# A change to a kernel

A Trainium2 kernel in raw Bass. Each change is traced through the code before it is run; then its result is given, and at the end why.

## The inputs

From the reference program:

~~~python
D_MODEL = 1024
BATCH = 1
SEQ = 512
DEPTH = 2
HEAD_DIM = 64
EPS = 1e-6
NEG_INF = -1e30
A_HEADS = 8
A_BRANCHES = ((128, 1), (512, 4), (2048, 16))
T5_BUCKETS = 32
T5_MAX_DIST = 1024
B_HEADS = 8
B_Q_RANK = 768
B_KV_RANK = 256
B_NOPE = 64
B_ROPE = 32
B_V = 64
ROPE_BASE = 10000.0
ATTN_BLOCK = 128
C_GROUPS = 8
C_GROUP_W = 64
C_CHUNK = 128
C_WIDTH = C_GROUPS * C_GROUP_W
D_HEADS = 8
GRID_W = 64
NA_ROWS = 8
NA_COLS = 16
FFN_HIDDEN = -(-8 * D_MODEL // (3 * 256)) * 256
A_WIDTH = A_HEADS * HEAD_DIM
D_WIDTH = D_HEADS * HEAD_DIM
EVEN_IN = 3 * A_WIDTH + B_Q_RANK + B_KV_RANK + B_ROPE
EVEN_MIX = A_WIDTH + B_HEADS * B_V
ODD_IN = 2 * C_WIDTH + 3 * D_WIDTH
ODD_MIX = C_WIDTH + D_WIDTH
N_EVEN = (DEPTH + 1) // 2
N_ODD = DEPTH // 2
DEPTH_2 = 1
HEAD_SIZE = 64
D_RWKV = D_MODEL
N_HEADS_RWKV = D_RWKV // HEAD_SIZE
DECAY_RANK = 64
AAA_RANK = 64
GATE_RANK = 128
VRES_RANK = 32
D_CONV = D_MODEL
CONV_WIDTH = 31
D_FF = 4 * D_MODEL
RMS_EPS = 1e-6
LN_EPS = 1e-5
DEPTH_3 = 1
def setup_inputs(seed=0):
    out = dict(first_inputs(seed))
    for name, value in second_inputs(seed + 1).items():
        if name != "x":
            out[name + "_2"] = value
    for name, value in third_inputs(seed + 2).items():
        if name != "x":
            out[name + "_3"] = value
    return out
def setup_inputs(seed=0):
    import zlib
    import numpy as np
    out = dict(_drawn_inputs(seed))
    spreads = {}
    factors = {'w_decay_up_2': 5.265,
     'k_k_2': 2.712,
     'gn_gain_2': 4.637,
     'gn_bias_2': 8.0,
     'conv_b_2': 8.0,
     'conv_ln_gain_2': 4.426,
     'conv_ln_bias_2': 8.0,
     'rel_bias_3': 6.65,
     'norm_mix_g_3': 3.576,
     'm_conv_w_3': 3.237,
     'm_conv_b_3': 200.0,
     'm_norm_g_3': 27.861,
     'da_lambda_3': 8.0,
     'da_norm_g_3': 25.915,
     'norm_ffn_g_3': 4.461,
     'ffn_conv_b_3': 4.79,
     'norm_ple_g_3': 200.0,
     'w_ple_gate_3': 28.744,
     'norm_final_g_3': 24.369,
     'p_3': 8.0,
     'w_ple_3': 8.0}
    for name, (base, spread) in spreads.items():
        noise = np.random.default_rng([zlib.crc32(name.encode()), seed]).standard_normal(out[name].shape)
        drawn = base * np.exp(spread * noise) if base else spread * noise
        out[name] = __import__('jax').numpy.asarray(drawn.astype(out[name].dtype))
    for name, factor in factors.items():
        out[name] = (out[name] * factor).astype(out[name].dtype)
    return out
~~~

## The kernel

This version passes the check below. Parts that the changes do not touch are left out, as marked.

~~~python
import math
from contextlib import ExitStack
import numpy as np
import concourse.bass as bass
from concourse import mybir
F32 = mybir.dt.float32
F32R = mybir.dt.float32r
ACT = mybir.ActivationFunctionType
ALU = mybir.AluOpType
AX = mybir.AxisListType.X
P = 128
S = 512
ST = S // P
D = 1024
DT = D // P
HD = 64
SLAB = 4096
# ... lines 18 to 23 left out
NEG = -1e30
LCH = 64
# ... lines 26 to 29 left out
    def __init__(self, nc, ctx, name, step=1, credit=8):
        self.sem = ctx.enter_context(nc.semaphore(name))
        self.step, self.credit = step, credit
        self.base = credit * step
    def done(self, n):
        return (n + 1) * self.step + self.base
    def freed(self, n, depth):
        return (n + 1 - depth) * self.step + self.base
    def advance(self, n):
        self.base += n * self.step
# ... lines 40 to 50 left out
def constants():
# ... lines 52 to 57 left out
    out["c_logtimes"] = np.tile(np.where(times > 0, np.log(np.maximum(times, 1)), NEG).astype(f), (8, 1))
    out["c_causal_d"] = np.tile(np.where(d <= 0, 0, NEG).astype(f), (8, 1))
# ... lines 60 to 71 left out
    sq = [i == j, np.ones((P, P), bool), i + j == P - 1, same,
# ... lines 73 to 85 left out
SQ = dict(ident=0, ones=1, flip=2, headones=3)
NTOP = 4
MASK = dict(upper=0, upper_incl=1, lev0=2, lev1=3, lev2=4, lev3=5, lev4=6, lev5=7, lev0t=8, eye=9)
NMASK = 10
# ... lines 90 to 94 left out
VOFF, NVEC = {}, 0
for _n, _k in VECS:
    VOFF[_n] = NVEC
    NVEC += _k
def build(nc, a, out, scratch, stop=None):
# ... lines 100 to 106 stand in the diff
            return ctx.enter_context(nc.sbuf_tensor(name, shape, F32, allow_name_mangling=True))
        def sb_both(ctx, name, shape):
            with nc.sbuf_tensor(name + "_cut", shape, F32R, allow_name_mangling=True) as seen:
                pass
            return sb(ctx, name, shape), seen
        weights_here = [sem("weights_here0", 16), sem("weights_here1", 16)]
        tile_done = sem("tile_done")
        rounded = sem("rounded")
        cut = sem("cut")
        cut_acts = sem("cut_acts")
        act_took = sem("act_took")
        dve_took = sem("dve_took")
# ... lines 119 to 124 stand in the diff
        flipped = sem("flipped")
        rows_stored = sem("rows_stored", 16)
        grid_stored = sem("grid_stored", 16)
        stored = sem("stored", 16)
        squared = sem("squared")
        tail_sq = sem("tail_sq")
        tail_hi = sem("tail_hi")
        tail_sum = sem("tail_sum")
        scaled = sem("scaled")
        early_hi = sem("early_hi")
        summed = sem("summed")
        rooted = sem("rooted")
# ... lines 137 to 149 stand in the diff
        ada_prod = sem("ada_prod")
        ada_sum = sem("ada_sum")
        ada_red = sem("ada_red")
# ... lines 153 to 157 left out
        mq = {n: sem("mq_" + n, 16 if n == "table" else 1) for n in ("table", "sq", "sum", "lo", "stat", "root", "ready", "kpe")}
        gated = sem("gated")
        mp = {n: sem("mp_" + n, 16 if n in ("stored", "rows", "last_rows", "band") else 1) for n in
              ("hi", "lo", "made", "took", "pre", "log", "e4", "stored", "conv", "rows", "last_rows", "band", "bcol_t")}
        en = {n: sem("en_" + n) for n in ("turned", "p_t", "ple", "rounded", "cut", "stat", "root", "scaled", "sg", "sig", "xdone", "sq", "sum", "y", "col", "rcol",
                                          "out_act", "out_dve")}
        mx = {n: sem("mx_" + n, 16 if n in ("spilled", "back") else 1) for n in ("both", "stat", "root", "shaped", "hi", "lo", "rounded", "cut", "act", "dve", "glu", "prod", "own", "zsum", "mean",
                                          "centered", "sq", "sqsum", "var", "scaled", "silu", "xr", "lo_in", "partsum", "spilled", "lo_act", "back")}
        rk = {n: sem("rk_" + n) for n in ("kk", "k2", "rks", "keysq", "keysum", "ss", "rn", "made", "spread", "bonsum", "bon", "ba", "ba_took",
                                          "ab", "ab_sb", "yinit", "ka", "mk_took", "tr", "tr_sb", "c", "p", "p_sb", "yy", "y", "w", "w_sb",
                                          "u", "u_sb", "h", "h_sb", "y_out", "yc", "ysq", "var", "rstd", "yn", "turn", "out", "fin")}
        mg = dict(words=mq["table"], root=mq["root"], wt=en["turned"], wt_took=mp["took"], sub=mx["centered"], vn=en["scaled"], mixed=mixed,
                  gated=gated, turned=turned)
        with nc.Block() as block:
# ... lines 172 to 178 stand in the diff
        ring, ring_cut = sb_both(top, "ring", [P, 2, SLAB])
        ring_hi_f, ring_hi = sb_both(top, "ring_hi", [P, 2, SLAB])
        pool_words = ring_hi_f[:].rearrange("p s c -> p (s c)")
        work = sb(top, "work", [P, 4, S])
        sqsum, r_row = work[:, 2, :], work[:, 3, :]
        r_col = sb(top, "r_col", [P, ST])
        squares = sb(top, "squares", [P, NTOP, P])
        vecs = sb(top, "vecs", [P, NVEC])
        eps = sb(top, "eps", [P, 4])
        mod, c_act = sb(top, "mod", [P, 48]), sb(top, "c_act", [P, DT])
        gains = sb(top, "gains", [P, 4, DT])
        gain_m, gain_f, gain_fm, gain_23 = (gains[:, n, :] for n in range(4))
        ident, ones, headones = (squares[:, SQ[n], :] for n in ("ident", "ones", "headones"))
        bank = [top.enter_context(nc.psum_tensor(f"bank{i}", [P, S], F32)) for i in range(8)]
# ... lines 193 to 195 left out
        def projection(n, load, dmas=1):
            plan.append(dict(n=n, load=load, dmas=dmas, at=len(plan), s0=0, split=True, fresh=False, words=SLAB))
            return plan[-1]
        def follow(*fresh, plainly=(), from_zero=()):
            at = 0
            for g in plan:
                at = 0 if any(g is z for z in from_zero) else at
# ... lines 203 to 218 left out
        def issue(sp, g, j, idx):
            last = g["load"](sp, ring[:, idx[1], :], j, idx[1]) if g.get("by_slot") else g["load"](sp, ring[:, idx[1], :], j)
            for d in last:
                d.then_inc(weights_here[idx[1]].sem, 16)
        def run_ahead(sp, g, used, between=None):
# ... lines 224 to 231 left out
        def tail_on_act(act, n, gain, both=None):
            act.wait_ge(dve_took.sem, dve_took.done(n))
            if n >= 3:
                act.wait_ge(tail_sum.sem, tail_sum.done(n - 3))
            if both:
                act.activation(work[:, n % 2, :] if n else both["one"], x[:, n, :], ACT.Square)
                act.activation(both["tmp"][n % 2] if n else sqsum, x[:, n, :], ACT.Square, scale=both["gain"](n)).then_inc(tail_sq.sem, 1)
            else:
                act.activation(work[:, n % 2, :] if n else sqsum, x[:, n, :], ACT.Square).then_inc(tail_sq.sem, 1)
            if gain:
                act.activation(h_hi[:, n, :], x[:, n, :], ACT.Copy, scale=gain(n)).then_inc(tail_hi.sem, 1)
# ... lines 243 to 245 left out
        def tail_on_pool(pool, both=None):
            pool.wait_ge(tail_sq.sem, tail_sq.done(0))
            for n in range(1, DT):
                pool.wait_ge(tail_sq.sem, tail_sq.done(n))
                if both:
                    pool.tensor_tensor(both["one"], both["one"], work[:, n % 2, :], ALU.add)
                pool.tensor_tensor(sqsum, sqsum, both["tmp"][n % 2] if both else work[:, n % 2, :], ALU.add)
                pool.drain().then_inc(tail_sum.sem, 1)
# ... lines 254 to 269 left out
        def project(g, lo, hi=None, src=None, cut_here=(), scalar=None, vector=None, kts=None, group=1, tiles=None, mode="ch", cols=None,
# ... lines 271 to 276 left out
            n, s0 = g["n"], g["s0"]
# ... lines 278 to 311 left out
                dve.wait_ge(weights_here[slot].sem, weights_here[slot].done(g["dmas"] * (j // 2 + 1) - 1) + (0 if i is None else i * (16 * g["dmas"])))
# ... lines 313 to 406 left out
                dve.wait_ge(weights_here[slot].sem, weights_here[slot].done(g["dmas"] * used + nxt["dmas"] - 1))
# ... lines 408 to 574 left out
        def norm(src, n, gain, dst, eps_col=0, shift=None, tail=None):
# ... lines 576 to 619 left out
        def tok_to_ch(src, tiles, take, extra_act=None):
# ... lines 621 to 638 left out
        def load_stage(*pairs):
            with nc.Block() as block:
                @block.sync
                def _(sp):
                    for dst, src in pairs:
                        sp.dma_start(dst, src).then_inc(loaded.sem, 16)
                    sp.wait_ge(loaded.sem, loaded.done(len(pairs) - 1))
            loaded.advance(len(pairs))
# ... lines 647 to 672 left out
        def attention(pairs, rows, q_of, k_of, scale, v_of, vdim, store, band=None, ops=None, causal=False, wide=None, at=h, beneath=None, each_pair=None, act_extra=None, dve_extra=None):
# ... lines 674 to 836 left out
        g_ev_in = listed([ev_words(1536), ev_words(2048), ev_words(0), ev_words(512), ev_words(2560, 32), ev_words(1024), ukv_words(0), uq_words(0), ukv_words(1), uq_words(4)])
# ... lines 838 to 863 left out
        g_out2 = split_k(a["w_out_2"], [8, 8])
# ... lines 865 to 878 left out
        follow(g_ev_out, g_od_out, g_out2, g_gates3, plainly=(g_lora, g_end),
               from_zero=(g_out2,))
        htiles, hcut, hhi = ([b[:, k, :] for k in range(DT)] for b in (h, h_cut, h_hi))
        tab_a, tab_d, _, grid_rows, rows_m = scratch
        def spill(k):
            return bass.AP(tensor=tab_a.tensor, offset=k * P * (2 * S - 1) + 2 * S, ap=[[S, P], [1, S]])
        def toeplitz_rows(band, table, hd):
            return band[:, hd, :], bass.AP(tensor=table.tensor, offset=hd * P * (2 * S - 1), ap=[[1, P], [1, BAND]])
        lay0 = ExitStack()
        q_a, q_a_cut = sb_both(lay0, "q_a", [P, 4, S])
        k_a_, v_a, v_b = (sb(lay0, n_, [P, 4, S]) for n_ in ("k_a0", "v_a", "v_b"))
        c_qkv, c_qkv_cut = sb_both(lay0, "c_qkv", [P, 8, S])
        c_hi_f, c_hi = sb_both(lay0, "c_hi", [P, 8, S])
        o_tok = c_hi_f[:, 0:4, :]
        q_b, k_b = h[0:96, :, :], h_hi_f[0:96, :, :]
        band_raw = ring[:].rearrange("p s c -> p (s c)")[:, 0:8 * BAND].rearrange("p (h j) -> p h j", h=8)
# ... lines 895 to 914 stand in the diff
                    sp.dma_start(rpb[:, 48:79], a["od_rpb"].rearrange("h r c -> (h r) c")).then_inc(grid_stored.sem, 16)
                    sp.wait_ge(dve_half.sem, dve_half.done(3))
                    sp.dma_start(tab_a[:, 0, :], toep[:, 0, 0:2 * S - 1]).then_inc(rows_stored.sem, 16)
# ... lines 918 to 937 stand in the diff
                    dve.wait_ge(padded.sem, padded.done(5))
                    for n, heads in enumerate((8, 8, 4, 4)):
                        dve.wait_ge(turned.sem, turned.done(n))
                        cols = slice(n % 2 * S, n % 2 * S + S)
                        dve.tensor_tensor(toep[0:heads, n // 2, cols], bank[4 + n][0:heads, :], mask8[0:heads, n // 2, cols],
# ... lines 943 to 973 stand in the diff
            halves = [slice(0, SLAB // 2), slice(SLAB // 2, SLAB)]
            def on_act(act, i, u):
                if i == 2 and 2 <= u < 6:
                    src, lo, hi = tiles[u - 2]
                    act.activation(hi, src, ACT.Copy).then_inc(early_hi.sem, 1)
                if i == 3 and u in (0, 2):
                    if u == 0:
                        act.wait_ge(maxed.sem, maxed.done(3 * 8 - 1))
                        act.wait_ge(weights_here[slot].sem, weights_here[slot].done(0))
                    act.activation(ring_hi[:, slot, halves[u // 2]], ring[:, slot, halves[u // 2]], ACT.Copy).then_inc(early_hi.sem, 1)
            def on_dve(dve, i, u):
                if i == 2 and 3 <= u < 7:
                    src, lo, hi = tiles[u - 3]
                    dve.wait_ge(early_hi.sem, early_hi.done(u - 3))
                    dve.tensor_tensor(lo, src, hi.bitcast(F32), ALU.subtract)
                if i == 3 and u in (2, 4):
                    part = halves[u // 2 - 1]
                    dve.wait_ge(early_hi.sem, early_hi.done(3 + u // 2))
                    last = dve.tensor_tensor(ring_cut[:, slot, part], ring[:, slot, part], ring_hi[:, slot, part].bitcast(F32), ALU.subtract)
                    if u == 4:
                        last.then_inc(cut.sem, 1)
# ... lines 995 to 1002 left out
        def upright(band, heads, here, ops, add=None, raw=None):
            flat, n = band.rearrange("p h j -> p (h j)"), heads * 2
# ... lines 1005 to 1046 left out
        def ending(gain):
            BANKS, HALVES = 6, 2
            s0 = g_end["s0"]
            slot_of = lambda sl: (s0 + sl) % 2
            here = {0: 2, 1: 1, 2: 3}
            def until(eng, name, n):
                eng.wait_ge(en[name].sem, en[name].done(n))
# ... lines 1054 to 1086 left out
                            last.then_inc(en["turned"].sem, 1)
# ... lines 1088 to 1146 left out
                            act.activation(sq_last if n == DT - 1 else work[:, n % 2, :] if n else sqsum, x[:, n, :], ACT.Square).then_inc(en["sq"].sem, 1)
# ... lines 1148 to 1167 left out
                                dve.tensor_tensor(half(ring_cut, sl, c), half(ring, sl, c), half(ring_hi, sl, c).bitcast(F32), ALU.subtract).then_inc(en["cut"].sem, 1)
# ... lines 1169 to 1387 left out
        def copy_x(src, k):
            with nc.Block() as block:
                @block.vector
                def _(dve):
                    dve.tensor_copy(x[:, k, :], src)
        def rwkv(rkv, a_t, ld, gate):
            TURNS, LEV, G = S // LCH, 5, range(2)
            per = dict(kk=1, k2=1, rks=1, keysq=1, keysum=1, ss=1, rn=1, made=1, spread=1, bonsum=1, bon=1, ba=2, ba_took=2, ab=1,
                       ab_sb=1, yinit=1, ka=2, mk_took=2, tr=3, tr_sb=3, c=LEV, p=2 * LEV, p_sb=2 * LEV, yy=2 * LEV, y=2 * LEV, w=2, w_sb=2, u=2, u_sb=2,
                       h=2, h_sb=2, y_out=1, yc=1, ysq=1, var=1, rstd=1, yn=1, turn=1, out=1, fin=1)
            def until(eng, name, t, n=None):
# ... lines 1399 to 1426 stand in the diff
                def r_of(t):
                    return rkv[:, 0:DT, tok(t)]
# ... lines 1429 to 1457 left out
                with nc.Block() as block:
                    @block.tensor
                    def _(pe):
# ... lines 1461 to 1487 left out
                        def turned(to, src):
# ... lines 1489 to 1500 left out
                        for T in range(TURNS + 1):
                            t, new = T - 1, T < TURNS
# ... lines 1503 to 1565 left out
                                    last.then_inc(rk["yy"].sem, 1)
# ... lines 1567 to 1571 left out
                    def _(dve):
# ... lines 1573 to 1591 left out
                        def bonus(t):
                            until(dve, "bonsum", t)
                            until(dve, "fin", t - 3)
                            dve.tensor_tensor(bon[t % 3], by8(N), v_of(t), ALU.mult).then_inc(rk["bon"].sem, 1)
                        def center(t):
# ... lines 1597 to 1601 left out
                            dve.tensor_tensor(yc, by8(Y), wide(mean[:]), ALU.subtract).then_inc(rk["yc"].sem, 1)
# ... lines 1603 to 1619 left out
                        for T in range(TURNS + 1):
                            t, new, more = T - 1, T < TURNS, T + 1 < TURNS
                            ym = y_m[T % 2]
                            if new:
# ... lines 1624 to 1629 stand in the diff
                                dve.tensor_tensor(y_t, ab_sb, mask("lev0t"), ALU.mult)
                            if t >= 0:
                                for g in G:
                                    until(dve, "u", t, g)
                                    dve.tensor_copy(four(u_sb, g), by4(VV[g])).then_inc(rk["u_sb"].sem, 1)
                            if new:
                                dve.drain()
                                dve.tensor_tensor(ym, ym, eye8, ALU.add)
                                dve.tensor_tensor(y_t, y_t, eye8, ALU.add).then_inc(rk["yinit"].sem, 1)
# ... lines 1639 to 1651 left out
                            for l in range(LEV if new else 0):
# ... lines 1653 to 1674 left out
                                if l == 4:
                                    if more:
                                        spread_on(T + 1)
# ... lines 1678 to 1685 stand in the diff
                    def _(act):
                        def squares_of_keys(t):
                            until(act, "kk", t)
                            until(act, "spread", t - 1)
                            act.activation(sqk, kk, ACT.Square).then_inc(rk["keysq"].sem, 1)
# ... lines 1691 to 1693 left out
                        def growth(t):
                            act.activation(e_m, l_of(t), ACT.Exp, scale=DECAY).then_inc(rk["made"].sem, 1)
                        def key_roots(t):
# ... lines 1697 to 1699 left out
                            act.activation(nrm, nrm, ACT.Exp, scale=-0.5).then_inc(rk["rn"].sem, 1)
                        def square_of_y(t):
                            until(act, "yc", t)
                            until(act, "fin", t - 1)
                            act.activation(ysq, yc, ACT.Square).then_inc(rk["ysq"].sem, 1)
# ... lines 1705 to 1713 left out
                        for T in range(TURNS + 1):
                            t, new, more = T - 1, T < TURNS, T + 1 < TURNS
                            if t >= 0:
                                for g in G:
# ... lines 1718 to 1723 stand in the diff
                                until(act, "yinit", T - 1)
                                act.activation(ab_sb, by8(PP[0]), ACT.Copy).then_inc(rk["ab_sb"].sem, 1)
                                until(act, "y_out", T - 2)
                                for n, to in enumerate((b_t, k_t, v_s)):
                                    until(act, "tr", T, n)
                                    act.activation(to[T % 2], by8(PP[1 - n % 2]), ACT.Copy).then_inc(rk["tr_sb"].sem, 1)
                            for l in range(LEV if new else 0):
                                for g in G:
# ... lines 1732 to 1736 left out
                                    act.activation(four(p_sb, g), by4(PP[g]), ACT.Copy).then_inc(rk["p_sb"].sem, 1)
# ... lines 1738 to 1753 left out
                    def _(pool):
                        def scaled_keys(t):
                            until(pool, "spread", t - 1)
                            pool.tensor_tensor(kk, k_of(t), per_head("k_k"), ALU.mult).then_inc(rk["kk"].sem, 1)
                        def mixed_keys(t):
# ... lines 1759 to 1763 left out
                            pool.drain().then_inc(rk["k2"].sem, 1)
                        def bonus_terms(t):
# ... lines 1766 to 1768 left out
                            pool.tensor_tensor(rks, rks, per_head("r_k"), ALU.mult).then_inc(rk["rks"].sem, 1)
# ... lines 1770 to 1780 left out
                        mixed_keys(0)
                        bonus_terms(0)
                        for T in range(TURNS + 1):
# ... lines 1784 to 1789 stand in the diff
                                        until(pool, "p", (n - 3) // LEV, 2 * ((n - 3) % LEV) + 1)
                                    pool.tensor_tensor(c_m[n % 3], ab_sb, mask(f"lev{l + 1}"), ALU.mult).then_inc(rk["c"].sem, 1)
                                    if more and l == 1:
# ... lines 1793 to 1796 left out
                                        bonus_terms(T + 1)
                            if t >= 0:
# ... lines 1799 to 1815 stand in the diff
            project(g, [hidden_cut[:, k, :] for k in range(HT)], hi, src=[hidden[:, k, :] for k in range(HT)], cut_here=range(8, HT),
                    vector=add_to_x, kts=g["kts"], group=g["group"], **bodies)
        def down(g, hidden, hidden_cut, hidden_hi, tail):
            HT = FF1 // P
            with ExitStack() as ctx:
                more = ctx.enter_context(nc.sbuf_tensor("hidden_hi2", [P, 11, S], F32R, allow_name_mangling=True))
                hi = [hidden_hi[:, k, :] for k in range(8)] + [more[:, k, :] for k in range(11)] + [h_hi[:, 5 + k, :] for k in range(3)]
                project(g, [hidden_cut[:, k, :] for k in range(HT)], hi, src=[hidden[:, k, :] for k in range(HT)], cut_here=range(8, HT),
                        vector=add_to_x, kts=g["kts"], group=g["group"], tail=tail, late_from=5)
        def cut_early(hidden, hidden_cut, hidden_hi, ready):
            def on_act(act):
                ready(act)
                for k in range(8):
                    act.activation(hidden_hi[:, k, :], hidden[:, k, :], ACT.Copy).then_inc(early_hi.sem, 1)
            def on_dve(dve):
                for k in range(8):
                    dve.wait_ge(early_hi.sem, early_hi.done(k))
                    dve.tensor_tensor(hidden_cut[:, k, :], hidden[:, k, :], hidden_hi[:, k, :].bitcast(F32), ALU.subtract)
            return on_act, on_dve
        def modulation(ctx):
            ada_w, ada_acc = sb(ctx, "ada_w", [P, DT, 512]), sb(ctx, "ada_acc", [P, 3, 512])
            GU = 11
# ... lines 1838 to 1841 left out
            def multiply(act, c):
                act.wait_ge(ada_here.sem, ada_here.done(c))
                for k in range(DT):
                    act.activation(ada_w[:, k, :], ada_w[:, k, :], ACT.Copy, scale=c_act[:, k:k + 1]).then_inc(ada_prod.sem, 1)
# ... lines 1846 to 1867 left out
        def mixing_front(z, gl, rkv, lo, keep, r_final, ld, a_t):
            TAPS, BANKS, HALVES = 31, 6, 2
            NS, s0 = len(mix_slabs), g_mix["s0"]
# ... lines 1871 to 1878 left out
            tiles = []
# ... lines 1880 to 1898 left out
            def until(eng, name, n):
                eng.wait_ge(mx[name].sem, mx[name].done(n))
# ... lines 1901 to 1988 left out
                        act.activation(tmp[k % 2] if k else total, z[:, k, :], ACT.Square).then_inc(mx["sq"].sem, 1)
# ... lines 1990 to 2044 left out
                                          ALU.subtract).then_inc(mx["cut"].sem, 1)
# ... lines 2046 to 2070 left out
                    dve.scalar_tensor_tensor(sum_both, sum_x, EPS, sum_fx, ALU.mult, ALU.add).then_inc(mx["both"].sem, 1)
# ... lines 2072 to 2162 left out
                        pool.drain().then_inc(mx["sqsum"].sem, 1)
# ... lines 2164 to 2171 left out
        def gated_ffn(g_gu, g_down, tail, with_modulation=False):
            with ExitStack() as ctx:
# ... lines 2174 to 2197 left out
                GU = 11
# ... lines 2199 to 2223 left out
                project(g_gu, hcut, hhi, rms=True, vector=gate_and_mul, act_body=gu_act, pool_body=gu_pool, early=early,
                        sp_body=gu_sp, pe_body=gu_pe, pe_wait=gu_pe_wait, dve_body=gu_dve, sp_last=lambda sp: fetch(sp, GU - 2))
# ... lines 2226 to 2264 left out
                down_background(g_down, hidden, hidden_cut, hidden_hi,
                                dict(sp_body=down_sp, act_body=down_act, pool_body=down_pool, pe_body=down_pe, pe_wait=down_pe_wait, dve_body=down_dve,
# ... lines 2267 to 2273 left out
        with lay0:
            with ExitStack() as ctx:
# ... lines 2276 to 2278 left out
                def until(eng, name, n):
                    eng.wait_ge(mq[name].sem, mq[name].done(n))
# ... lines 2281 to 2293 left out
                def take_ev(dve, j, m, ps, n, s):
                    if j < 2:
# ... lines 2296 to 2301 stand in the diff
                        dve.tensor_tensor(k_b[0:64, 2 * m, :], ps[0:64, :], rkv[0:64, :], ALU.mult)
                        return dve.tensor_tensor(k_b[0:64, 2 * m + 1, :], ps[64:128, :], rkv[64:128, :], ALU.mult)
# ... lines 2304 to 2306 left out
                    dve.drain()
                    return dve.tensor_tensor(q_b[64:96, head, :], q_b[64:96, head, :], ssq[64:96, m % 2, :], ALU.add)
# ... lines 2309 to 2314 stand in the diff
                    if j in (1, 2):
                        for k in range(4 * j - 4, 4 * j):
                            act.wait_ge(dve_took.sem, dve_took.done(k))
                            if k in (3, 4, 5, 7):
                                until(act, "sum", summands.index(k - 2))
                            act.activation(c_hi[:, k, :], c_qkv[:, k, :], ACT.Copy, scale=c_gain(k))
                            act.activation(ssq[:, k // 6, :] if k in (0, 6) else work[:, k % 2, :], c_qkv[:, k, :], ACT.Square).then_inc(mq["sq"].sem, 1)
# ... lines 2322 to 2335 left out
                def c_on_dve(dve, j):
                    if j in (2, 3):
                        for k in range(4 * j - 8, 4 * j - 4):
                            until(dve, "sq", k)
                            dve.scalar_tensor_tensor(c_qkv_cut[:, k, :], c_qkv[:, k, :], c_gain(k), c_hi[:, k, :].bitcast(F32), ALU.mult, ALU.subtract).then_inc(mq["lo"].sem, 1)
# ... lines 2341 to 2363 left out
                    if j == 6:
                        until(pe, "lo", 7)
# ... lines 2366 to 2379 stand in the diff
                return dve.tensor_scalar(o_tok[:, u // 2, (i * 2 + u % 2) * HD:(i * 2 + u % 2 + 1) * HD], ps[:, 0:HD], r, None, ALU.mult)
            def bands_in(sp):
# ... lines 2382 to 2385 left out
            q_b_hi, k_b_hi = (ring_hi[:].rearrange("p s c -> p (s c)")[:, c:c + 8 * S].rearrange("p (k s) -> p k s", k=8) for c in (0, 8 * S))
            attention(4, 96, lambda i: q_b[:, 2 * i:2 * i + 2, :], lambda i: k_b[:, 2 * i:2 * i + 2, :], 96 ** -0.5,
                      lambda i, u, t: v_b[:, t, (i * 2 + u % 2) * HD:(i * 2 + u % 2 + 1) * HD], HD, to_o_tok, wide=(q_b_hi, k_b_hi, h_cut, h_hi), at=c_qkv,
# ... lines 2389 to 2402 left out
            project(g_ev_out, [b[:, k, :] for b, n in ((q_a_cut, 0), (c_hi, 4)) for k in range(n, n + 4)], [c_qkv_cut[:, k, :] for k in range(8)],
                    src=[b[:, k, :] for b, n in ((q_a, 0), (c_hi_f, 4)) for k in range(n, n + 4)],
                    cut_here=range(4), k_order=[4, 5, 6, 7, 0, 1, 2, 3], vector=add_to_x, tail=lambda k: vec("norm_ffn0", k))
        gated_ffn(g_gu0, g_down0, lambda k: vec("norm_mix1", k))
        with ExitStack() as lay1:
# ... lines 2408 to 2415 left out
            with ExitStack() as ctx:
# ... lines 2417 to 2421 left out
                def until(eng, name, n):
                    eng.wait_ge(mg[name].sem, mg[name].done(n))
# ... lines 2424 to 2482 left out
                        last.then_inc(mg["mixed"].sem, 1)
# ... lines 2484 to 2488 left out
                        last.then_inc(mg["turned"].sem, 1)
# ... lines 2490 to 2503 left out
                project(g_od_in, hcut, hhi, rms=True, scalar=keep_od, scalar_tiles=lambda j: () if j in (2, 3) else (0, 1, 2, 3),
                        vector=lambda dve, j, m, ps, n, s: dve.tensor_tensor((q_d, k_d)[j - 2][:, m, :], ps[:], r_row, ALU.mult),
                        vector_tiles=lambda j: (0, 1, 2, 3) if j in (2, 3) else (), mode=lambda j: "ch" if j in (2, 3) else "tok", cols=lambda j: 512,
                        sp_body=words_here, sp_last=lambda sp: bands_of(sp, early_heads), sp_end=late_bands, pe_body=turn_weights, pe_wait=weights_taken,
# ... lines 2508 to 2529 left out
        with ExitStack() as blk2:
            with ExitStack() as lay2:
# ... lines 2532 to 2536 left out
                lo = work[:, 0:2, :]
                with ExitStack() as ctx:
# ... lines 2539 to 2547 stand in the diff
            with ExitStack() as ctx:
                hidden, hidden_cut = sb_both(ctx, "hidden2", [P, FF2 // P, S])
                extra_f, extra = sb_both(ctx, "hidden_hi", [P, 8, S])
                def relu_sq(act, j, m, ps, n, s):
                    act.activation(work[:, m, :], ps[:], ACT.Relu)
                    act.drain()
                    return act.activation(hidden[:, n, :], work[:, m, :], ACT.Square)
                project(g_ff_in, hcut, hhi, src=htiles, cut_here=range(DT), scalar=relu_sq, looped=True,
# ... lines 2556 to 2587 left out
                    def until(eng, name, n):
                        eng.wait_ge(mp[name].sem, mp[name].done(n))
# ... lines 2590 to 2678 left out
                                sp.dma_start(bass.AP(tensor=rows_m.tensor, offset=start[u], ap=[[ROW, MH], [1, wide[u]]]), e4[:, u, 0:wide[u]]).then_inc(mp["stored"].sem, 16)
# ... lines 2680 to 2875 left out
~~~

## The check

Each version is built for the chip and then run in the instruction-level simulator with its race detector on. The run must end, and the outputs must be finite and agree with the reference within bounds. A version can fail by a data race, a semaphore race, a deadlock, NaN or inf, wrong values, a read of memory that it has not written, or a refusal by the build. The simulator fills memory that was never written with NaN and refuses most reads of bytes that still belong to an earlier tile.

## Change 1, to the kernel above

~~~diff
--- before.py
+++ after.py
@@ -100,7 +100,7 @@
     top = ExitStack()
     with top:
         counts = []
-        def sem(name, step=1, credit=8):
+        def sem(name, step=1, credit=0):
             counts.append(Count(nc, top, name, step, credit))
             return counts[-1]
         def sb(ctx, name, shape):
@@ -119,6 +119,7 @@
         act_half = sem("act_half")
         dve_half = sem("dve_half")
         loaded = sem("loaded", 16)
+        vecs_here = sem("vecs_here", 16)
         bands_here = sem("bands_here", 16)
         padded = sem("padded", 16)
         bands_a = sem("bands_a", 16)
@@ -137,13 +138,13 @@
         turned = sem("turned")
         staged = sem("staged")
         scored = sem("scored")
-        maxed = sem("maxed")
-        exped = sem("exped")
-        weighed = sem("weighed")
-        pturned = sem("pturned")
-        pcopied = sem("pcopied")
-        mixed = sem("mixed")
-        outdone = sem("outdone")
+        maxed = sem("maxed", credit=8)
+        exped = sem("exped", credit=8)
+        weighed = sem("weighed", credit=8)
+        pturned = sem("pturned", credit=8)
+        pcopied = sem("pcopied", credit=8)
+        mixed = sem("mixed", credit=8)
+        outdone = sem("outdone", credit=8)
         consts_made = sem("consts_made")
         pool_did = sem("pool_did")
         ada_here = sem("ada_here", 16)
@@ -172,7 +173,8 @@
             @block.sync
             def _(sp):
                 for c in counts:
-                    sp.sem_inc(c.sem, c.base)
+                    if c.base:
+                        sp.sem_inc(c.sem, c.base)
         x = sb(top, "x", [P, DT, S])
         h, h_cut = sb_both(top, "h", [P, DT, S])
         h_hi_f, h_hi = sb_both(top, "h_hi", [P, DT, S])
@@ -895,20 +897,20 @@
         band_a = pool_words[:, 0:8 * BAND].rearrange("p (h j) -> p h j", h=8)
         with ExitStack() as ctx:
             xtok = h[:].rearrange("p k s -> p (k s)").rearrange("p (t d) -> p t d", t=ST)
-            onehot = pool_words[0:32, 0:2048].rearrange("p (n c) -> p n c", n=2)
-            mask8, toep = (pool_words[0:8, c:c + 2048].rearrange("p (n c) -> p n c", n=2) for c in (2048, 4096))
-            rpb, table = pool_words[0:120, 6144:6144 + 127], pool_words[0:32, 6272:6288]
+            flat_of = lambda t: t[:].rearrange("p k s -> p (k s)")
+            onehot = flat_of(k_a_)[0:32, :].rearrange("p (n c) -> p n c", n=2)
+            mask8, toep = (flat_of(t)[0:8, :].rearrange("p (n c) -> p n c", n=2) for t in (v_a, v_b))
+            rpb, table = q_a[0:120, 0, 0:127], q_a[0:32, 1, 0:16]
             gain0 = lambda k: vec("norm_mix0", k)
+            sq = [c_hi_f[:, k, :] for k in range(DT)]
+            halves = [slice(0, SLAB // 2), slice(SLAB // 2, SLAB)]
             with nc.Block() as block:
                 @block.sync
                 def _(sp):
-                    for dst, src in ((table[:, 0:8], a["t5_bias"]), (table[:, 8:12], a["rel_bias_3"]),
-                                     (onehot[:, 0, :], a["c_onehot_a"]), (onehot[:, 1, :], a["c_onehot_d"]),
-                                     (mask8[:, 0, :], a["c_logtimes"]), (mask8[:, 1, :], a["c_causal_d"])):
-                        sp.dma_start(dst, src).then_inc(padded.sem, 16)
-                    for dst, src in ((squares[:], a["c_squares"][:, 0:NTOP * P].rearrange("p (n q) -> p n q", n=NTOP)),
-                                     (xtok, a["x"].rearrange("(t p) d -> p t d", p=P)), (vecs[:], a["vecs"])):
+                    for dst, src in ((xtok, a["x"].rearrange("(t p) d -> p t d", p=P)),
+                                     (squares[:], a["c_squares"][:, 0:NTOP * P].rearrange("p (n q) -> p n q", n=NTOP))):
                         sp.dma_start(dst, src).then_inc(loaded.sem, 16)
+                    sp.dma_start(vecs[:], a["vecs"]).then_inc(vecs_here.sem, 16)
                     for j in range(2):
                         issue(sp, g_ev_in, j, (0, j))
                     sp.wait_ge(consts_made.sem, consts_made.done(0))
@@ -918,20 +920,18 @@
                     sp.dma_start(tab_d[:, 0, :], toep[0:4, 1, 0:2 * S - 1]).then_inc(stored.sem, 16)
                     sp.wait_ge(grid_stored.sem, grid_stored.done(0))
                     sp.dma_start(grid_rows.rearrange("h (r c) -> (h r) c", c=127), rpb).then_inc(stored.sem, 16)
-                    sp.wait_ge(rows_stored.sem, rows_stored.done(0))
-                    sp.wait_ge(stored.sem, stored.done(1))
                 @block.tensor
                 def _(pe):
                     pe.wait_ge(padded.sem, padded.done(5))
                     for n, (c0, heads) in enumerate(((0, 8), (0, 8), (8, 4), (8, 4))):
                         nc.tensor.matmul(bank[4 + n][0:heads, :], table[:, c0:c0 + heads], onehot[:, n // 2, n % 2 * S:n % 2 * S + S],
                                          start=True, stop=True).then_inc(turned.sem, 1)
-                    pe.wait_ge(loaded.sem, loaded.done(2))
+                    pe.wait_ge(loaded.sem, loaded.done(1))
                     for k in range(DT):
                         if k >= 4:
-                            pe.wait_ge(dve_took.sem, dve_took.done(k - 4))
+                            pe.wait_ge(dve_half.sem, dve_half.done(k - 4))
                         for t in range(ST):
-                            last = nc.tensor.transpose(bank[k % 4][:, t * P:(t + 1) * P], xtok[:, t, k * P:(k + 1) * P], ident)
+                            last = nc.tensor.transpose(bank[k][:, t * P:(t + 1) * P], xtok[:, t, k * P:(k + 1) * P], ident)
                         last.then_inc(turned.sem, 1)
                 @block.vector
                 def _(dve):
@@ -943,31 +943,49 @@
                                           ALU.add).then_inc(dve_half.sem, 1)
                     for k in range(DT):
                         dve.wait_ge(turned.sem, turned.done(4 + k))
-                        dve.tensor_copy(x[:, k, :], bank[k % 4][:]).then_inc(dve_took.sem, 1)
-                    dve.wait_ge(turned.sem, turned.done(DT + 3))
+                        dve.tensor_copy(x[:, k, :], bank[k][:])
+                    dve.wait_ge(vecs_here.sem, vecs_here.done(0))
+                    dve.drain()
                     for k in range(DT):
                         tail_on_dve(dve, k, gain0)
+                    for n, part in enumerate(halves):
+                        dve.wait_ge(early_hi.sem, early_hi.done(n))
+                        last = dve.tensor_tensor(ring_cut[:, 0, part], ring[:, 0, part], ring_hi[:, 0, part].bitcast(F32), ALU.subtract)
+                    last.then_inc(cut.sem, 1)
                 @block.scalar
                 def _(act):
+                    for dst, src in ((table[:, 0:8], a["t5_bias"]), (table[:, 8:12], a["rel_bias_3"]),
+                                     (onehot[:, 0, :], a["c_onehot_a"]), (onehot[:, 1, :], a["c_onehot_d"]),
+                                     (mask8[:, 0, :], a["c_logtimes"]), (mask8[:, 1, :], a["c_causal_d"])):
+                        act.dma_start(dst, src).then_inc(padded.sem, 16)
+                    act.wait_ge(vecs_here.sem, vecs_here.done(0))
                     for k in range(DT):
-                        if k == 0:
-                            act.wait_ge(turned.sem, turned.done(DT + 3))
-                        tail_on_act(act, k, gain0)
+                        act.wait_ge(turned.sem, turned.done(4 + k))
+                        act.activation(h_hi[:, k, :], bank[k][:], ACT.Copy, scale=gain0(k)).then_inc(tail_hi.sem, 1)
+                    act.wait_ge(weights_here[0].sem, weights_here[0].done(g_ev_in["dmas"] - 1))
+                    for part in halves:
+                        act.activation(ring_hi[:, 0, part], ring[:, 0, part], ACT.Copy).then_inc(early_hi.sem, 1)
+                    for k in range(DT):
+                        act.activation(sq[k], bank[k][:], ACT.Square).then_inc(tail_sq.sem, 1)
                 @block.gpsimd
                 def _(pool):
                     for c, v in enumerate((EPS, LN_EPS, GN_EPS, EPS * EPS)):
                         pool.memset(eps[:, c:c + 1], v)
                     pool.memset(rpb, 0.0).then_inc(consts_made.sem, 1)
-                    tail_on_pool(pool)
+                    for k in range(1, DT):
+                        pool.wait_ge(tail_sq.sem, tail_sq.done(k))
+                        pool.tensor_tensor(sqsum, sqsum if k > 1 else sq[0], sq[k], ALU.add)
+                        pool.drain().then_inc(tail_sum.sem, 1)
+            assert g_ev_in["s0"] == 0
+            g_ev_in["precut"] = True
             tail_over(gain0)
-            loaded.advance(3)
+            early_hi.advance(2)
+            loaded.advance(2)
+            vecs_here.advance(1)
             padded.advance(6)
             grid_stored.advance(1)
-            rows_stored.advance(1)
-            stored.advance(2)
             consts_made.advance(1)
             turned.advance(DT + 4)
-            dve_took.advance(DT)
             dve_half.advance(4)
         def cut_beneath(g, tiles):
             slot = g["s0"]
@@ -1399,28 +1417,30 @@
                 if t >= 0:
                     eng.wait_ge(rk[name].sem, rk[name].done(t * per[name] + (per[name] - 1 if n is None else n)))
             with ExitStack() as ctx:
-                flat, at = [pool_words, ring[:].rearrange("p s c -> p (s c)"), work[:].rearrange("p k s -> p (k s)")], [0, 0, 0]
+                slot = g_out2["s0"]
+                flat, at = [pool_words, x[:].rearrange("p k s -> p (k s)"), ring[:, 1 - slot, :], work[:].rearrange("p k s -> p (k s)")], [0, 0, 0, 0]
+                assert slot == 0
                 def tiles(n=1):
                     got = []
                     for _ in range(n):
-                        r = next(i for i in range(3) if at[i] + S <= flat[i].shape[1])
+                        r = next(i for i in range(4) if at[i] + S <= flat[i].shape[1])
                         got.append(flat[r][:, at[r]:at[r] + S].rearrange("p (c q) -> p c q", c=DT))
                         at[r] += S
                     return got if n > 1 else got[0]
-                masks = flat[2][:, 0:NMASK * LCH].rearrange("p (n q) -> p n q", n=NMASK)
-                at[2] = NMASK * LCH
+                masks = flat[3][:, 0:NMASK * LCH].rearrange("p (n q) -> p n q", n=NMASK)
+                at[3] = NMASK * LCH
+                c_m, (y_t, p_sb, ab_sb), (k2, rks) = tiles(3), tiles(3), tiles(2)
                 m_ak, m_rb, m_rk, v_s, b_t, k_t, y_m, hs = (tiles(2) for _ in range(8))
-                y_t, p_sb, ab_sb, u_sb = tiles(4)
-                c_m, bon = tiles(3), tiles(3)
-                kk, e_m, k2, nrm, rks = tiles(5)
+                u_sb, bon = tiles(), tiles(3)
+                kk, e_m, nrm = tiles(3)
                 yc, fin = tiles(2)
                 sqk, ysq, w_sb = nrm, fin, u_sb
                 e_all = sb(ctx, "e_all", [P, DT, 1 + LCH])
                 e_p, e_c = e_all[:, :, 0:LCH], e_all[:, :, 1:1 + LCH]
                 eend, rest = sb(ctx, "eend", [P, 2, DT]), sb(ctx, "k_rest", [P, DT])
                 mean, var = sb(ctx, "gn_mean", [P, DT]), sb(ctx, "gn_var", [P, DT])
-                load_stage((masks, a["c_masks"].rearrange("p (n q) -> p n q", n=NMASK)))
                 heads = [slice(0, 64), slice(64, 128)]
+                halves = [slice(0, SLAB // 2), slice(SLAB // 2, SLAB)]
                 PP, UU, VV, Y, N = bank[0:2], bank[2:4], bank[4:6], bank[6], bank[7]
                 def tok(t):
                     return slice(t * LCH, (t + 1) * LCH)
@@ -1624,6 +1644,8 @@
                                 for g in G:
                                     x4 = UU[g][:].rearrange("p (c two q) -> p c two q", c=4, two=2)
                                     until(dve, "ba", T, g)
+                                    if T == 0 and g == 0:
+                                        dve.wait_ge(loaded.sem, loaded.done(0))
                                     dve.tensor_tensor(four(ym, g), x4[:, :, 1, :], mask("lev0", 4), ALU.mult)
                                     dve.tensor_tensor(four(m_rb[T % 2], g), x4[:, :, 0, :], mask("upper_incl", 4), ALU.mult).then_inc(rk["ba_took"].sem, 1)
                                 until(dve, "ab_sb", T)
@@ -1678,8 +1700,14 @@
                                     if t >= 0:
                                         emit(t)
                             if not new:
+                                def split_half(n):
+                                    dve.wait_ge(early_hi.sem, early_hi.done(n))
+                                    part = halves[n]
+                                    return dve.tensor_tensor(ring_cut[:, slot, part], ring[:, slot, part], ring_hi[:, slot, part].bitcast(F32), ALU.subtract)
+                                split_half(0)
                                 center(t)
                                 variance(t)
+                                split_half(1).then_inc(cut.sem, 1)
                                 normed(t)
                                 emit(t)
                     @block.scalar
@@ -1718,6 +1746,11 @@
                                     until(act, "w", t, g)
                                     until(act, "y_out", t - 1)
                                     act.activation(four(w_sb, g), by4(VV[g]), ACT.Copy).then_inc(rk["w_sb"].sem, 1)
+                            if not new:
+                                until(act, "yy", T - 1)
+                                act.wait_ge(weights_here[slot].sem, weights_here[slot].done(0))
+                                for part in halves:
+                                    act.activation(ring_hi[:, slot, part], ring[:, slot, part], ACT.Copy).then_inc(early_hi.sem, 1)
                             if new:
                                 until(act, "ab", T)
                                 until(act, "c", T - 1)
@@ -1784,6 +1817,8 @@
                             t, new, more = T - 1, T < TURNS, T + 1 < TURNS
                             if new:
                                 until(pool, "ab_sb", T)
+                                if T == 0:
+                                    pool.wait_ge(loaded.sem, loaded.done(0))
                                 for l in range(LEV):
                                     n = T * LEV + l
                                     if n >= 3:
@@ -1799,17 +1834,17 @@
                                 finish(t)
                     @block.sync
                     def _(sp):
-                        for k in range(DT):
-                            sp.dma_start(x[:, k, :], spill(k)).then_inc(mx["back"].sem, 16)
-                        sp.wait_ge(mx["back"].sem, mx["back"].done(DT - 1))
-                mx["back"].advance(DT)
+                        sp.dma_start(masks, a["c_masks"].rearrange("p (n q) -> p n q", n=NMASK)).then_inc(loaded.sem, 16)
+                        issue(sp, g_out2, 0, (0, slot))
+                loaded.advance(1)
+                early_hi.advance(2)
+                g_out2["precut"] = True
                 for name, n in per.items():
                     rk[name].advance(n * TURNS)
             with nc.Block() as block:
                 @block.sync
                 def _(sp):
-                    for j in range(2):
-                        issue(sp, g_out2, j, (0, (g_out2["s0"] + j) % 2))
+                    issue(sp, g_out2, 1, (0, 1 - slot))
         def down_background(g, hidden, hidden_cut, hidden_hi, bodies):
             HT = FF1 // P
             hi = [hidden_hi[:, k, :] for k in range(8)] + [h_cut[:, k, :] for k in range(8)] + [h_hi[:, k, :] for k in range(6)]
@@ -2296,6 +2331,8 @@
                         return dve.tensor_tensor(c_qkv[:, j * 4 + m, :], ps[:], r_row, ALU.mult)
                     if j == 4:
                         return dve.tensor_tensor(kr[64:128, 0, :], ps[0:64, :], r_row[0:64, :], ALU.mult)
+                    if j == 2 and m == 0:
+                        rows_gone(dve)
                     if j in (2, 3):
                         return dve.tensor_tensor((q_a, k_a_)[j - 2][:, m, :], ps[:], r_row, ALU.mult)
                     if j == 6:
@@ -2309,6 +2346,7 @@
                 def keep_v(act, j, m, ps, n, s):
                     if j == 8 and m == 0:
                         until(act, "ready", 0)
+                        rows_gone(act)
                     to, col = (v_a, r_col) if j == 5 else (v_b, rkv_col)
                     return act.activation(to[:, m, :], ps[:], ACT.Copy, scale=col[:, m:m + 1])
                 def c_on_act(act, j):
@@ -2366,14 +2404,20 @@
                 def roots_read(pe, j, m):
                     if j == 6 and m == 1:
                         until(pe, "root", 0)
+                def rows_gone(eng):
+                    eng.wait_ge(rows_stored.sem, rows_stored.done(0))
+                    eng.wait_ge(stored.sem, stored.done(1))
                 def table_here(sp, j):
                     if j == 1:
+                        rows_gone(sp)
                         sp.dma_start(cs[:], a["c_turn"]).then_inc(mq["table"].sem, 16)
                 project(g_ev_in, hcut + [c_qkv_cut[:, k, :] for k in range(DT)], hhi + [c_hi[:, k, :] for k in range(DT)], rms=True, kts=g_ev_in["kts"],
                         vector=take_ev, vector_tiles=lambda j: () if j in (5, 8) else (0, 1, 2, 3), scalar=keep_v,
                         scalar_tiles=lambda j: (0, 1, 2, 3) if j in (5, 8) else (), tiles=lambda j: [64] if j == 4 else [P] * 4,
                         mode=lambda j: "tok" if j in (5, 8) else "ch", cols=lambda j: 64 if j == 4 else 512, sp_body=table_here, pe_body=c_on_pe,
                         pe_wait=roots_read, act_body=c_on_act, dve_body=c_on_dve, pool_body=c_on_pool, slab_pre=swapped_columns)
+                rows_stored.advance(1)
+                stored.advance(2)
                 for name, n in dict(table=1, sq=DT, sum=6, lo=DT, stat=1, root=1, ready=1, kpe=1).items():
                     mq[name].advance(n)
             def to_o_tok(dve, i, u, ps, r):
@@ -2539,9 +2583,18 @@
                     keep, r_final = sb(ctx, "keep", [P, 26]), sb(ctx, "r_final", [P, S])
                     mixing_front(z, gate_a, rkv, lo, keep, r_final[:], ld, a_t)
                 rwkv(rkv, a_t, ld, gate_a)
+                def x_back(sp, j):
+                    if j == 1:
+                        for k in range(DT):
+                            sp.dma_start(x[:, k, :], spill(k)).then_inc(mx["back"].sem, 16)
+                def add_modulated(dve, j, m, ps, n, s):
+                    if n == 0:
+                        dve.wait_ge(mx["back"].sem, mx["back"].done(DT - 1))
+                    return dve.scalar_tensor_tensor(x[:, n, :], ps[:], mod[:, 16 + n:17 + n], x[:, n, :], ALU.mult, ALU.add)
                 project(g_out2, [rkv_cut[:, k, :] for k in range(DT)] + [z_cut[:, k, :] for k in range(DT)], [rkv_cut[:, DT + k, :] for k in range(2 * DT)],
                         src=[rkv[:, k, :] for k in range(DT)] + [z[:, k, :] for k in range(DT)], cut_here=range(2 * DT), kts=g_out2["kts"], group=2,
-                        vector=lambda dve, j, m, ps, n, s: dve.scalar_tensor_tensor(x[:, n, :], ps[:], mod[:, 16 + n:17 + n], x[:, n, :], ALU.mult, ALU.add))
+                        vector=add_modulated, sp_body=x_back)
+                mx["back"].advance(DT)
             norm(x, DT, lambda k: gain_f[:, k:k + 1], h, shift=lambda k: mod[:, 24 + k:25 + k])
             s_one = sb(late, "s_one", [P, S])
             gain3 = lambda k: gain_23[:, k:k + 1]
~~~

### Trace

1. The diff, hunk by hunk.
- `sem` default credit goes from 8 to 0; `sem_inc` runs only for a nonzero base; seven counts keep 8; `vecs_here` is added.
- First stage: `onehot`, `mask8`, `toep`, `rpb` and `table` move from `pool_words` (`ring_hi`) to `k_a_`, `v_a`, `v_b`, `q_a`. Transposes use banks 0 to 7. ACT reads the banks for `h_hi` and the squares. Slab 0 of `g_ev_in` is cut early. The waits on the table stores leave.
- `rwkv`: scratch moves onto `pool_words`, `x`, one ring slot and `work`. Mask load and `g_out2` slab 0 are issued inside the block, and slab 0 is cut in the last turn.
- `take_ev`, `keep_v`, `table_here`: `rows_gone` takes the store waits.
- `g_out2` project: `x` returns through `x_back` and `add_modulated`.

2. Credits. `done(n)` is (n+1)*step+base, positive at base 0 for n ≥ 0. `freed(n, depth)` is the only printed formula that can go below zero. The rwkv `until` is guarded by `if t >= 0`; `tail_on_act` by `if n >= 3`. Most of the seven counts that keep credit 8 belong to attention by their names. The other users of `freed` are left out, so nothing is shown against the rest.

3. Sizes. `k_a_`, `v_a` and `v_b` are [P,4,512], 2048 words, so (n c) with n=2 gives two rows of 1024. `rpb` is row 0, words 0 to 126, of `q_a`; `table` is row 1, words 0 to 15. The pool memset of `rpb` and ACT's table DMAs touch different bytes. `sq` takes the eight rows of `c_hi_f`.

4. First stage, PE. Tables go to banks 4 to 7 with turned 1 to 4. Transposes k=0..3 use banks 0..3. At k=4 the wait is `dve_half.done(0)`=1, which DVE raises after reading bank 4; at k=7 it is 4, after bank 7. No bank is rewritten unread. `loaded.done(1)`=32 covers `xtok` and `squares`, and the full sum of two DMAs is needed, so an early partial completion of one cannot pass it.

5. Does DVE write `h_cut` over `xtok` (both `h`) before PE has finished? The removed wait was turned.done(11). The copy loop's k=7 wait is `turned.done(4 + k)`=done(11), the same value, and comes before `tail_on_dve`. After it come `vecs_here` and a drain, so `x` has landed. The body of `tail_on_dve` is left out; ACT gives it eight `tail_hi` increments as before.

6. DVE and ACT on bank k. DVE waits turned.done(4+k) and runs `dve.tensor_copy(x[:, k, :], bank[k][:])`. ACT waits the same value and runs `act.activation(h_hi[:, k, :], bank[k][:], ...)`. Nothing orders the two reads. The Trainium skill's PSUM page says two engines on one bank and quadrant collide, reads against reads included. No byte is written by either, so it is no race of values. It could still be met as a bank conflict if the check counts reads; the printed text does not say that it does. This stays open as the main risk.

7. Squares. ACT's second loop reads bank k after its own first loop; no PE write follows in the block. The pool waits tail_sq.done(1) before adding `sq[0]` and `sq[1]`, then one more per k up to 7, giving 7 `tail_sum` increments, as `tail_on_pool` gave. `work[:, 2, :]` is first written at k=1, from `sq[0]`, so no unwritten read occurs.

8. Early cut of `g_ev_in`. ACT waits `weights_here[0].done(dmas-1)`, writes two halves of `ring_hi` slot 0 and gives early_hi 1 and 2. DVE waits each and writes `ring_cut` in place; ACT has finished with that half. `cut` rises once, the form `cut_beneath` uses. The moved tables no longer lie in `ring_hi`. The handling of `precut` in `project` is left out.

9. Stores in flight. `toep` (`v_b`) and `rpb` (`q_a`) are still being read when the block ends. The first write of `q_a` is j=2, m=0, where `rows_gone(dve)` precedes the multiply. The first write of `v_b` is j=8, m=0, where `rows_gone(act)` precedes. `v_a` (j=5) and `k_a_` (j=3) had only engine readers. SP waits at j=1, before later reads of `tab_a`. `stored.done(1)`=32 needs both DMAs in full. Advances follow the project, so the waited values match.

10. rwkv scratch. Tiles are 512 words: 16 in `pool_words`, 8 in `x`, 8 in ring slot 1, 2 in `work` after 640 mask words; total 34. The requests are 3+3+2+16+1+3+3+2=33. The first eight (`c_m`, `y_t`, `p_sb`, `ab_sb`, `k2`, `rks`) fill exactly `ring_hi` slot 0. `yc` is the last of slot 1; `fin` sits at words 640 to 1151 of `work`, clear of the masks.

11. Masks. DVE waits `loaded.done(0)` at T=0, g=0 before `lev0`, and everything later on DVE follows in order. The pool waits before `lev1`. No printed earlier mask reader exists; the older code's reload of `x` during this block shows that nothing live lay in `x`.

12. Last turn, T=8. ACT waits yy of turn 7, its last, then overwrites those eight tiles. `p_sb` feeds yy. `c_m` feeds p, which comes before yy, and the pool's `ab_sb` reads feed `c_m`. `k2` and `rks` of turn 7 are made in T=6 under `more`. Could DVE still touch `y_t` after the final yy? Those DVE lines are left out. `y_m` is doubled and `y_t` single, which suggests `y_t` ends with its levels, but this is not proved.

13. Cycle? DVE at T=8 waits early_hi from ACT. ACT gives both halves after its `w_sb` copies, before any printed need for `center`. PE's yy of turn 7 needs nothing from T=8. There is no loop. DVE's second half raises `cut`.

14. `g_out2`. Slab 0 lands in ring slot 0, outside the scratch; slab 1 is issued in a later block, after slot 1's tiles are dead. `x_back` issues eight loads at j=1 and DVE waits all 128 counts before tile 0. `table_here` shows that the body is called with j=1. Whether `g_out2` has one DMA per slab is left out.

15. Weighing. The riskiest new access is ACT and DVE both reading bank k in the first stage; it breaks values only on a chip-level collision rule, and no line orders it. Next comes the overwrite of `ring_hi` slot 0, closed for the printed readers by `until(act, "yy", T - 1)`. All other moved waits are found again before the first access they guard. The forecast is a pass, with a bank conflict as the likeliest failure.

Verdict before the run: it passes the check (chance of passing: 64 in 100).

### Result

The version failed with a data race.

~~~text
PsumBankConflict: PSUM bank conflict (core 0): Activation READ(bank0) and the earlier DVE READ(bank0) both use PSUM bank 0, partitions 0-31, and nothing orders them: the earlier instruction is DVE instruction #5 and engine Activation is only synchronized with DVE instructions through #0.
Prior Instruction I-174 : DVE TensorCopy wait:S[turned]>=5 out=[dt.float32@x_71_set:[[4096, 128], [1, 512]]] in=[dt.float32@bank0_set:[[512, 128], [1, 512]]] 
Current Instruction I-221 : ACT Activation wait:S[turned]>=5 out=[dt.float32r@h_hi_cut_74_set:[[4096, 128], [1, 512]]] in=[dt.float32@bank0_set:[[512, 128], [1, 512]], 0, dt.float32@vecs_83_set:[[746, 128], [1, 1]], 0] func=ActivationFunctionType.Copy  update:S[tail_hi]++1
~~~

## Trying a fix

Step 6 found this fault: I-174 is DVE's copy of bank0, I-221 ACT's scaled copy, and both wait only for turned>=5. A repair needs a DVE completion count before each ACT read. Restoring `dve_took` covers all eight banks and ACT's later squares.

~~~diff
--- before.py
+++ after.py
@@ -944,5 +944,5 @@
                     for k in range(DT):
                         dve.wait_ge(turned.sem, turned.done(4 + k))
-                        dve.tensor_copy(x[:, k, :], bank[k][:])
+                        dve.tensor_copy(x[:, k, :], bank[k][:]).then_inc(dve_took.sem, 1)
                     dve.wait_ge(vecs_here.sem, vecs_here.done(0))
                     dve.drain()
@@ -962,4 +962,5 @@
                     for k in range(DT):
                         act.wait_ge(turned.sem, turned.done(4 + k))
+                        act.wait_ge(dve_took.sem, dve_took.done(k))
                         act.activation(h_hi[:, k, :], bank[k][:], ACT.Copy, scale=gain0(k)).then_inc(tail_hi.sem, 1)
                     act.wait_ge(weights_here[0].sem, weights_here[0].done(g_ev_in["dmas"] - 1))
@@ -987,4 +988,5 @@
             consts_made.advance(1)
             turned.advance(DT + 4)
+            dve_took.advance(DT)
             dve_half.advance(4)
         def cut_beneath(g, tiles):
~~~

Copy k raises `dve_took` to k+1 on completion, and ACT waits for k+1 before reading bank k. Its square loop follows all eight waits. DVE's copies wait only on PE, so no cycle arises, and the advance by `DT` matches eight increments. The remaining risk is a second fault the first one hid: `precut` in the left-out body of `project`, the `g_out2` slab count, or scratch reuse in `rwkv`. These printed parts look consistent, so a pass is likelier. Chance of passing: 73 in 100.

The patched version passed the check.

The run confirms that ordering ACT behind DVE's copies clears the conflict and that no second fault follows in the simulator; the patched version was not run on a chip. The patch cures the fault. It gives up only ACT's freedom to read a bank before DVE's copy of that bank has ended.

"A repair needs a DVE completion count" is too narrow: DVE waiting for ACT's reads would also order them. That no cycle arises rests on `padded` too: DVE waits for it before its copies, and ACT issues the DMAs that raise it before its own first wait.

## Why change 1 failed

The deciding rule, from the message and the Trainium skill's PSUM page: two engines on one bank and quadrant must be ordered, two reads included. Before the change ACT read `x` in `tail_on_act`, after `dve_took`, and left the banks alone.

On a chip the run can go wrong: the skill measured ScalarE-read with VectorE-read raising `PSUM_COLLISION`, status 1004, readers mostly getting wrong data. ACT waits for `vecs_here` first, so overlap is possible, not certain.

The trace in hindsight. Step 6 cited the rule that reads collide, then said "the printed text does not say that it does". The rule leaves no exception for two reads. Its comfort that "it is no race of values" does not hold either: neither engine writes the bank, yet colliding readers mostly get wrong data. The cited rule and the two equal waits on `turned` were enough to forecast a data race.

Step 15 repeats the error: it ranks the collision as a risk and forecasts a pass.

Step 7 tested the Square loop only against PE writes. ACT's `act.activation(sq[k], bank[k][:], ACT.Square)` had no wait on DVE's copies either, so it belonged to the same fault. In the patched version it follows ACT's eight waits on `dve_took`.

The sums hold on recount: 33 tiles asked of 34, `loaded.done(1)`=32, seven pool sums. The overwrite of `ring_hi` slot 0 and the `y_t` question of step 12 stand unchanged in the patched version. The simulator's race detector reported nothing there, but the DVE lines that would show why are left out.

To carry over. When a change makes two engines access one PSUM bank and quadrant, look for a wait or a chain of waits that orders one access after the other: a shared wait on the PE producer does not order them, and two unordered reads already conflict.
